# A change to a kernel

A Trainium2 kernel in raw Bass. Each change is traced through the code before it is run; then its result is given, and at the end why.

## The inputs

From the reference program:

~~~python
D_MODEL = 1024
BATCH = 1
SEQ = 256
DEPTH = 1
N_META = 16
EPS = 1e-6
SB_HEADS = 8
SB_HEAD_DIM = D_MODEL // 16
SB_WIDTH = SB_HEADS * SB_HEAD_DIM
SB_BLOCK = 128
GLA_HEADS = 4
GLA_DV = D_MODEL // 8
GLA_DK = GLA_DV // 2
GLA_WIDTH = GLA_HEADS * GLA_DV
GLA_KW = GLA_HEADS * GLA_DK
GLA_GATE_RANK = 16
GLA_TAU = 16.0
GLA_CHUNK = 64
MIX_WIDTH = SB_WIDTH + GLA_WIDTH
IN_SPLITS = [SB_WIDTH, SB_WIDTH, SB_WIDTH, GLA_KW, GLA_KW, GLA_WIDTH, GLA_WIDTH, GLA_GATE_RANK]
IN_COLS = sum(IN_SPLITS)
PEER_HEADS = 8
PEER_NKEYS = 128
PEER_TOPK = 16
PEER_QDIM = 128
PEER_HALF = PEER_QDIM // 2
N_EXPERTS = PEER_NKEYS * PEER_NKEYS
PEER_BLOCK = 256
N_HEADS = 8
HEAD_DIM = 128
ATTN_WIDTH = N_HEADS * HEAD_DIM
N_IDX_HEADS = 8
IDX_DIM = 64
TOPK_MAX = 256
CONV_WIDTH = D_MODEL
CONV_K = 3
D_FF = ((8 * D_MODEL // 3 + 255) // 256) * 256
Q_BLOCK = 128
IDX_SCALE = (N_IDX_HEADS ** -0.5) * (IDX_DIM ** -0.5)
PROJ_WIDTH = int(sum(_PROJ_SIZES))
_drawn_inputs = setup_inputs
def setup_inputs(seed=0):
    out = dict(first_inputs(seed))
    for name, value in second_inputs(seed + 1).items():
        if name != "x":
            out[name + "_2"] = value
    return out
def setup_inputs(seed=0):
    import zlib
    import numpy as np
    out = dict(_drawn_inputs(seed))
    spreads = {}
    factors = {'norm_ffn_g_2': 4.068, 'norm_final_g_2': 2.824}
    for name, (base, spread) in spreads.items():
        noise = np.random.default_rng([zlib.crc32(name.encode()), seed]).standard_normal(out[name].shape)
        drawn = base * np.exp(spread * noise) if base else spread * noise
        out[name] = __import__('jax').numpy.asarray(drawn.astype(out[name].dtype))
    for name, factor in factors.items():
        out[name] = (out[name] * factor).astype(out[name].dtype)
    return out
~~~

## The kernel

This version passes the check below. Parts that the changes do not touch are left out, as marked.

~~~python
import math
from contextlib import ExitStack
import numpy as np
import concourse.bass as bass
from concourse import mybir
F32 = mybir.dt.float32
F32R = mybir.dt.float32r
BF16 = mybir.dt.bfloat16
U32 = mybir.dt.uint32
ALU = mybir.AluOpType
ACT = mybir.ActivationFunctionType
AX = mybir.AxisListType
P = 128
D = 1024
C = D // P
META = 16
REAL = 256
T = META + REAL
EPS = 1e-6
SB_HEADS, SB_DIM = 8, 64
GLA_HEADS, GLA_DK, GLA_DV = 4, 64, 128
# ... lines 22 to 29 left out
ROW = 2 * D
# ... lines 31 to 34 left out
IDX_HEADS, IDX_DIM = 8, 64
KEEP = min(256, T // 4)
IDX_SCALE = (IDX_HEADS ** -0.5) * (IDX_DIM ** -0.5)
CONV_K = 3
D_FF = ((8 * D // 3 + 255) // 256) * 256
# ... lines 40 to 42 left out
COLS = 128
# ... lines 44 to 51 left out
    first, at = {}, 0
    for name, n in counts:
        first[name] = at
        at += n
    return first, dict(counts), at
FIRST, COUNT, BLOCKS = stages()
SMALL = {}
_at = 0
for _name, _n in (("glr", C * GLA_RANK), ("gate_up", GLA_HEADS * GLA_DK), ("norm1", C), ("norm2", C),
                  ("norm_ffn", C), ("sb_norm", 4),
                  ("gla_norm", 4), ("b_gate", 2), ("conv", CONV_K * C)):
    SMALL[_name] = (_at, _n)
# ... lines 64 to 70 stand in the diff
                  ("w_in_2_values_0", 8), ("w_in_2_features", 44), ("w_in_2_values", 4),
                  ("w_in_2_gates", 16), ("w_conv_out_2", 8), ("w_attn_out_2", 8), ("w_out_2", 8), ("w_gate_up_2", 2 * FF)):
    TILE0[_name] = _at
    _at += _n
BANKS = 4
WORK = 30020
TILES = _at
EARLY_AT, EARLY_STEP = SLOTS // 2 + 42, 10
BANK = [g % 2 if g < TILE0["w_out"] or 0 <= g - TILE0["w_peer_q"] < 8 else g % 2 + 2 if 0 <= g - TILE0["w_in_2_values_0"] < 8
# ... lines 80 to 84 left out
VALUE_AT = [512, 768, 0, 256]
SKIP_2 = [META] * 4 + [META - CONV_K + 1] * 16 + [META] * 8 + [0] * 8 + [META] * 8
PAIR = 2 * META
OWN_FROM = 6
OWN = (0, 5, 10, 15, 20, 26, 32)
def build(nc, stream, rows_dram, small_dram, keys_dram, kiwi_dram, gain_dram, x_dram, gain_rows_dram, meta_2_dram, out_dram):
    with ExitStack() as ctx:
        def sb(name, shape, dt=F32):
            return ctx.enter_context(nc.sbuf_tensor(name, shape, dt))
        def sem(name):
            return ctx.enter_context(nc.semaphore(name))
        ps = ctx.enter_context(nc.psum_tensor("ps", [P, 8, 512], F32))
        work = sb("work", [P, WORK])
        ring = sb("ring", [P, RING, BLOCK])
        res = sb("res", [P, C, T])
        w_hi = sb("w_hi", [P, RING, BLOCK], F32R)
        w_lo = sb("w_lo", [P, RING, BLOCK], F32R)
        x_hi = sb("x_hi", [P, C * T], F32R)
        x_lo = sb("x_lo", [P, C * T], F32R)
        x_peer = sb("x_peer", [P, C * REAL], F32R)
        peer_root = sb("peer_root", [P, 2])
        keys_sb = sb("keys_sb", [P, KEYS_COLS])
        small = sb("small", [P, SMALL_COLS])
        norm1_gain = sb("norm1_gain", [P, C])
        ones = sb("ones", [P, P])
        eps = sb("eps", [P, 1])
        zeros = sb("zeros", [P, P])
        ident = sb("ident", [P, P])
# ... lines 113 to 119 stand in the diff
        spare = sb("spare", [P, 2 * T])
        var, rstd = spare[:, 0:T], spare[:, T:2 * T]
        def tokens_of(x, n):
            return x[:, 0:C * n].rearrange("p (c t) -> p c t", c=C)
        x_parts = {n: (tokens_of(x_hi, n), tokens_of(x_lo, n)) for n in (T, REAL)}
        def view(name):
            at, n = SMALL[name]
            return small[:, at:at + n]
        glr_w = view("glr").rearrange("p (c n) -> p c n", c=C)
# ... lines 129 to 140 left out
        one = carve([("feat", 16 * T), ("ones_t", T), ("vtok", 3 * D), ("kbd", 4 * P), ("vbd", 512),
# ... lines 142 to 147 left out
        at = one_at["mix"]
        for name, n in (("gx", 2 * T), ("dq", 2 * REAL), ("eqm", 2 * REAL), ("eqw", 2 * P), ("km", 2 * PAIR), ("kx", 2 * P)):
# ... lines 150 to 175 left out
        sqh, rh = one["ke"], one["qall"][:, 0:2 * D].rearrange("p (k n) -> p k n", k=2)
# ... lines 177 to 185 left out
        for name, n in (("qp", PH * REAL), ("sc", CHAINS * 2 * NKEYS), ("v", 2 * TOPK), ("cand", SPREAD),
# ... lines 187 to 190 left out
                        ("diag", DIAGS * P), ("product", 2 * D), ("scaled", D), ("normed", D), ("stats", 24)):
# ... lines 192 to 196 left out
        sc = route["sc"].rearrange("p (c n) -> p c n", c=CHAINS)
        diag = route["diag"].rearrange("p (d n) -> p d n", d=DIAGS)
        expert = route["expert"].bitcast(U32)
        two = carve([("feat2", 60 * T), ("v2", D), ("kidup", T), ("wi", 16), ("score", 2 * T),
                     ("rel", 2 * T), ("selb", 2 * T), ("top8", 16), ("vis", 144), ("lm", 2 * T), ("pr", 2 * (META + T)),
                     ("stat", 4 * 16), ("pT", 2 * W), ("ya", C * REAL), ("yc", C * REAL),
                     ("yco", C * REAL)])
        kiwi_w = two["ya"][:, 0:KIWI_COLS].rearrange("p (c n) -> p c n", c=C)
        feat2 = two["feat2"].rearrange("p (n t) -> p n t", n=60)
# ... lines 206 to 211 stand in the diff
        pT = two["pT"].rearrange("p (t n) -> p t n", t=2)
        ya = two["ya"].rearrange("p (c t) -> p c t", c=C)
        yc = two["yc"].rearrange("p (c t) -> p c t", c=C)
        yco = two["yco"].rearrange("p (c t) -> p c t", c=C)
        QI, CU, CC, CB, KF, QF, GA, GB = 0, *range(4, 60, 8)
        ffa = carve([("ffa", FF * REAL), ("sg", 2 * REAL), ("up", 2 * REAL), ("out", 2 * D), ("gain", D), ("final_sq", 2 * D), ("final", 8)])
        hidden = ffa["ffa"].rearrange("p (n t) -> p n t", n=FF)
        sg = ffa["sg"].rearrange("p (n t) -> p n t", n=2)
# ... lines 220 to 225 left out
        landed = [sem(f"landed{i}") for i in range(RING)]
        block_begun, w_hi_ready, w_lo_ready = sem("block_begun"), sem("w_hi_ready"), sem("w_lo_ready")
        x_hi_ready, x_lo_ready = sem("x_hi_ready"), sem("x_lo_ready")
        keys_landed, kiwi_landed = sem("keys_landed"), sem("kiwi_landed")
        x_landed = [sem(f"x_landed{i}") for i in range(4)]
        small_landed, stored = sem("small_landed"), sem("stored")
        zeroed, consts = sem("zeroed"), sem("consts")
        vec_step, act_step, pool_step = sem("vec_step"), sem("act_step"), sem("pool_step")
        tile_ready = sem("tile_ready")
        tile_taken = [sem(f"tile_taken{i}") for i in range(BANKS)]
        squares_ready, folded, sum_ready, root_ready, normed = (
            sem(n) for n in ("squares_ready", "folded", "sum_ready", "root_ready", "normed"))
        glr_ready, glr_taken, gate_logits_ready, gate_biased, gate_soft = (
            sem(n) for n in ("glr_ready", "glr_taken", "gate_logits_ready", "gate_biased",
                             "gate_soft"))
        kbd_ready, z0_ready, z_ready, z_taken, soft_ready, sp_ready, s_ready, d_ready, a_ready = (
            sem(n) for n in ("kbd_ready", "z0_ready", "z_ready", "z_taken", "soft_ready", "sp_ready",
                             "s_ready", "d_ready", "a_ready"))
        vbd_ready, sb_out_ready, sb_mixed, pe_used_sp, sp_hi_ready, sp_lo_ready, exact_ready = (
            sem(n) for n in ("vbd_ready", "sb_out_ready", "sb_mixed", "pe_used_sp", "sp_hi_ready", "sp_lo_ready", "exact_ready"))
        z0_taken, q_zeroed = sem("z0_taken"), sem("q_zeroed")
        k_wide, wide_ready, wide_taken, mix_hi, mix_lo = (
            sem(n) for n in ("k_wide", "wide_ready", "wide_taken", "mix_hi", "mix_lo"))
        head_sq, head_sum, head_logged, head_rooted = (
            sem(n) for n in ("head_sq", "head_sum", "head_logged", "head_rooted"))
        q_exp_in, q_exp, q_decayed, k_exp, k_decayed, k_used = (
            sem(n) for n in ("q_exp_in", "q_exp", "q_decayed", "k_exp", "k_decayed", "k_used"))
        gla_masked, gla_out_ready, silu_ready, gla_mixed = (
            sem(n) for n in ("gla_masked", "gla_out_ready", "silu_ready", "gla_mixed"))
        residual, meta_values_ready = sem("residual"), sem("meta_values_ready")
        key_scores_ready, key_scores_taken, tops_shifted, tops_exp, experts_chosen, gates_ready = (
            sem(n) for n in ("key_scores_ready", "key_scores_taken", "tops_shifted", "tops_exp",
                             "experts_chosen", "gates_ready"))
        row_landed = [sem(f"row_landed{i}") for i in range(ROWS)]
        row_used, dotted, diag_ready, x_turned = (
            sem(n) for n in ("row_used", "dotted", "diag_ready", "x_turned"))
        gains_landed = sem("gains_landed")
        tok_scaled, tok_rooted, tok_kept, tok_normed, tok_turned, kept_turned, tok_squared, raw_squared = (
            sem(n) for n in ("tok_scaled", "tok_rooted", "tok_kept", "tok_normed", "tok_turned", "kept_turned", "tok_squared", "raw_squared"))
        early_hi, early_lo, xn_copied = sem("early_hi"), sem("early_lo"), sem("xn_copied")
        peer_hi, peer_lo, gained = sem("peer_hi"), sem("peer_lo"), sem("gained")
        peer_squared, peer_folded, peer_summed, peer_logged, peer_rooted, mix_lo_read = (
            sem(n) for n in ("peer_squared", "peer_folded", "peer_summed", "peer_logged", "peer_rooted", "mix_lo_read"))
        norm1_landed = sem("norm1_landed")
        meta_hi, meta_lo, glr_gained = sem("meta_hi"), sem("meta_lo"), sem("glr_gained")
        kiwi_ready, kiwi_taken, idx_ready, idx_taken = (
            sem(n) for n in ("kiwi_ready", "kiwi_taken", "idx_ready", "idx_taken"))
        logits_ready, masked_ready, probs_ready, probs_scaled, probs_turned, turned_taken = (
            sem(n) for n in ("logits_ready", "masked_ready", "probs_ready", "probs_scaled",
                             "probs_turned", "turned_taken"))
# ... lines 276 to 282 stand in the diff
            sem(n) for n in ("gain_landed", "down_ready", "final_step", "final_rooted", "out_ready"))
        X_MIX = 1
        X_CONV, X_ATTN = X_MIX + 1, X_MIX + 2
        HIDDEN0 = 2 * (X_ATTN + 1)
        AT_MIXED, AT_FFN = C, 2 * C
        def split_hi(act, b, turn=None):
            if b >= BLOCKS:
                return
            t, k = (0, b % RING) if turn is None else (turn, b % RING)
# ... lines 292 to 294 left out
            nc.scalar.activation(w_hi[:, k, :], ring[:, k, :], ACT.Copy).then_inc(w_hi_ready, 1)
# ... lines 296 to 302 left out
        def operand_hi(act, n, src, ready, value, each=1, halves=(0, 1), parts=None):
            parts = parts or x_parts[src.shape[2]]
            for half in halves:
# ... lines 306 to 308 left out
                nc.scalar.activation(parts[0][:, c, :], src[:, c, :], ACT.Copy).then_inc(x_hi_ready, 1)
# ... lines 310 to 369 left out
        def _(pool):
            g = nc.gpsimd
            for tile, value in ((ones[:, :], 1.0), (eps[:, :], EPS), (one["ones_t"], 1.0), (zeros[:, :], 0.0), (ident[:, :], 0.0),
# ... lines 373 to 379 left out
            g.affine_select(out=ident[:, :], in_=ident[:, :], compare_op=ALU.not_equal, fill=1.0, base=0,
# ... lines 381 to 383 left out
            v = one["rep"][0:PAIR, :].rearrange("p (h m) -> p h m", m=META)
# ... lines 385 to 394 left out
                                    pattern=[[1, n]], channel_multiplier=-1).then_inc(consts, 1)
            for n, (name, groups, size, inner) in enumerate((("bdtri", 8, META, META), ("blk64", 2, 64, 64),
                                                             ("bdm", 8, META, 64))):
                v = one[name].rearrange("p (g n) -> p g n", g=groups)
                g.affine_select(out=v, in_=v, compare_op=ALU.is_ge, fill=0.0, base=size - 1,
                                pattern=[[size, groups], [0, inner]],
                                channel_multiplier=-1).then_inc(pool_step, 1)
                pool.wait_ge(pool_step, n + 2)
                g.affine_select(out=v, in_=v, compare_op=ALU.is_ge, fill=0.0, base=0,
# ... lines 404 to 409 stand in the diff
                elif n == 8 or n % TOPK == 0:
                    pool.wait_ge(experts_chosen, n // TOPK + 2)
                if n >= ROWS:
                    pool.wait_ge(row_used, n - ROWS + 1)
                g.indirect_dma_start(
                    out=gathered[:, n % ROWS, :], out_offset=None, in_=rows_dram,
                    in_offset=bass.IndirectOffsetOnAxis(ap=expert[:, n:n + 1], axis=0)
                ).then_inc(row_landed[n % ROWS], 16)
            pool.wait_ge(dotted, SLOTS)
            g.memset(two["vis"], 0.0).then_inc(pool_step, 1)
# ... lines 420 to 425 stand in the diff
                g.tensor_tensor(yco[:, n, :], yco[:, n, :], feat2[:, GB + n, META:],
                                ALU.mult).then_inc(conv_gated, 1)
        QUERY_AT = {5: 6, 6: 14, 7: 22}
        AHEAD_AT = {8: 48, 9: 52}
        CONSTS = 12
        GLR_AFTER = 4
        @block.tensor
        def _(pe):
            mm = nc.tensor.matmul
# ... lines 435 to 476 left out
            def value_tile(b, g, j, first=0):
# ... lines 478 to 483 left out
                for c in range(C):
                    hi = w_hi[:, k:k + 2, c * P:(c + 1) * P]
                    lo = w_lo[:, k:k + 2, c * P:(c + 1) * P]
                    if j == 0:
                        i = mm(out[0:PAIR], x_meta[:, c, :, :], hi, start=c == 0, stop=False)
# ... lines 489 to 492 left out
                    if j == 0:
                        i = last = mm(out[0:PAIR], x_meta[:, c, :, :], lo, start=False, stop=c == C - 1)
# ... lines 495 to 527 left out
            def wide_scores():
                pe.wait_ge(q_decayed, 6)
                pe.wait_ge(k_wide, 3)
                for j in range(2):
                    mm(ps[:, 4, REAL * j:REAL * j + REAL], kx[:, j, :], qw[:, j, :, :, :], start=True, stop=True)
                    last = mm(ps[0:PAIR, 6 + j, :], km[:, j, :, :], qm[:, j, :, :, :], start=True, stop=True)
# ... lines 534 to 563 left out
            def suffix_sums(h):
# ... lines 565 to 579 left out
                mm(ps[:, 7, P:2 * P], ones[:, 0:P], sp_[:, h % 2, 2 * P:W], start=False, stop=True,
                   skip_group_check=True).then_inc(s_ready, 1)
# ... lines 582 to 587 left out
            def meta_values(half):
# ... lines 589 to 593 left out
                cols = slice(256 * half, 256 * half + 256)
                mm(ps[:, 5, cols], one["rep"][0:PAIR, :], vtok[0:PAIR, 0, cols], start=True,
                   stop=True).then_inc(meta_values_ready, 1)
            def gla_values():
                tiles_are_taken(pe, TILE0["w_in_values"] + 6)
                pe.wait_ge(gla_masked, 4)
                for h in range(GLA_HEADS):
                    o = ps[:, 2 + h // 2, 256 * (h % 2):256 * (h % 2) + 256]
                    cols = slice(512 + GLA_DV * h, 512 + GLA_DV * h + GLA_DV)
                    mm(o, vtok[:, 1, cols], A[:, h, 0:2 * P], start=True, stop=False)
                    mm(o[:, P:2 * P], vtok[:, 2, cols], A[:, h, 2 * P:W], start=False, stop=False)
                    last = mm(o, vtok[0:PAIR, 0, cols], A0[0:PAIR, h, :], start=False, stop=True)
# ... lines 606 to 612 left out
            def sb_values(half):
# ... lines 614 to 619 left out
                for h in range(4 * half, 4 * half + 4):
                    o = ps[64 * (h % 2):64 * (h % 2) + 64, 4 + h // 4, 256 * (h // 2 % 2):256 * (h // 2 % 2) + 256]
                    cols = slice(64 * h, 64 * h + 64)
                    i = mm(o, vtok[:, 1, cols], zm[:, h, 0:2 * P], start=True, stop=False)
                    if h in (4, 5):
                        i.then_inc(block_begun, 1)
                    mm(o[:, P:2 * P], vtok[:, 2, cols], zm[:, h, 2 * P:W], start=False, stop=False)
                    last = mm(o, one["vbd"][:, cols], zm[:, 8, 0:2 * P], start=False, stop=True)
# ... lines 628 to 691 left out
            def turn_tokens(t, bank):
                for c in range(C):
                    last = nc.tensor.transpose(ps[:, bank + c // 4, P * (c % 4):P * (c % 4) + P],
                                               xn2[:, c, P * t:P * t + P], ident[:, :])
# ... lines 696 to 728 left out
            def sum_squares():
                pe.wait_ge(peer_folded, 1)
                for t in range(2):
                    last = mm(ps[:, 7, t:t + 1], var[:, P * t:P * t + P], ones[:, 0:1], start=t == 0, stop=True,
                              skip_group_check=True)
# ... lines 734 to 738 left out
            def open_rows(t):
                for c in range(C):
                    mm(ps[:, Y_BANK[t] + c // 4, P * (c % 4):P * (c % 4) + P],
                       res[:, c, META + P * t:META + P * t + P], ident[:, :], start=c % 4 == 0, stop=False,
                       skip_group_check=True)
            def add_row(n):
                t, k = n // (SLOTS // 2), n % (SLOTS // 2)
                pe.wait_ge(diag_ready, n + 1)
                for j in range(2):
                    last = mm(ps[:, Y_BANK[t] + j, :], diag[:, n % DIAGS, :],
                              gathered[:, n % ROWS, D + 512 * j:D + 512 * j + 512],
                              start=False, stop=k == SLOTS // 2 - 1, skip_group_check=True)
                last.then_inc(row_used, 1)
            def turn_normed(half, at):
                pe.wait_ge(tok_normed, at)
                for c in range(4 * half, 4 * half + 4):
                    last = nc.tensor.transpose(ps[:, 6 + half, P * (c % 4):P * (c % 4) + P],
                                               route["normed"][:, P * c:P * c + P], ident[:, :])
                last.then_inc(tok_turned, 1)
            def turn_meta():
# ... lines 759 to 761 left out
                for c in range(C):
                    last = nc.tensor.transpose(ps[:, 6, META * c:META * c + META],
                                               route["normed"][0:META, P * c:P * c + P], ident[0:META, 0:META])
                last.then_inc(tok_turned, 1)
            def turn_kept(t):
                pe.wait_ge(tok_kept, t + 1)
                for c in range(C):
                    last = nc.tensor.transpose(ps[:, KEPT_BANK[t] + c // 4, P * (c % 4):P * (c % 4) + P],
                                               route["scaled"][:, P * c:P * c + P], ident[:, :])
# ... lines 771 to 812 left out
                if 0 <= m < 6 * EARLY_STEP and m % EARLY_STEP == 0:
                    t = m // EARLY_STEP
                    value_tile(FIRST["w_in_2_values_0"] + t // 2 * 2, TILE0["w_in_2_values_0"] + t, t % 2,
                               0 if t % 2 else 2 if t else 1)
            for t in (6, 7):
                value_tile(FIRST["w_in_2_values_0"] + 6, TILE0["w_in_2_values_0"] + t, t % 2, 0 if t % 2 else 2)
            def open_sums(chunks):
                for c in chunks:
                    tile_is_taken(pe, TILE0["w_out_2"] + c)
# ... lines 822 to 828 stand in the diff
                k = b % RING
                hi, lo = (x_hi[:, at:at + P] for at in (2 * k * REAL + P * t, (2 * k + 1) * REAL + P * t))
                first = None
                for x, w in ((hi, w_hi), (hi, w_lo), (lo, w_hi)):
                    for j in halves:
                        last = mm(ps[:, 4 + 2 * t + j, :], x, w[:, k, 512 * j:512 * j + 512],
                                  start=False, stop=True, skip_group_check=True)
                        first = last if first is None else first
                return first, last
            pe.wait_ge(early_hi, 3)
            pe.wait_ge(early_lo, 3)
            for half in range(2):
                turn_normed(half, 4 + half)
            b0, g0 = FIRST["w_in_2_features"], TILE0["w_in_2_features"]
            for n in range(4):
                column_block(b0 + n, g0 + n, T, operand=X_MIX if n == 0 else None, skip=SKIP_2[n], owed=n == 0)
                if n == 0:
                    turn_kept(1)
            xn = tokens_of(sq_late, T)
            pe.wait_ge(kiwi_landed, 16)
# ... lines 849 to 859 stand in the diff
                if n % 2 == 0:
# ... lines 861 to 867 stand in the diff
                rows = slice(64 * (h % 2), 64 * (h % 2) + 64)
                mm(ps[:, 4 + n % 2, 0:seen], feat2[rows, QI + h // 2, META + P * t:META + P * t + P],
                   two["kidup"][rows, 0:seen], start=True, stop=True).then_inc(idx_ready, 1)
            for n in range(3, 11, 2):
                with pe.Fori(n, n + 2) as i:
                    for k in range(RING):
                        column_block(b0 + k, g0 + k, T, i, i, skip=SKIP_2[n * RING])
            value_blocks("w_in_2_values", (2,))
            def attention_scores(n):
# ... lines 877 to 882 left out
            def attention_turn(n):
# ... lines 884 to 889 left out
                last = nc.tensor.transpose(turned[0:PAIR, 0:P], p[:, 0:PAIR], ident[:, :])
                for c in range(t + 1):
                    last = nc.tensor.transpose(turned[:, P * (c + 1):P * (c + 2)],
                                               p[:, PAIR + P * c:PAIR + P * (c + 1)], ident[:, :])
                last.then_inc(probs_turned, 1)
            def attention_values(n):
                t, h = n // 8, n % 8
                pe.wait_ge(turned_taken, n + 1)
                if n >= 8 and n % 4 == 0:
# ... lines 899 to 911 stand in the diff
                    column_block(b0 + n, g0 + n, T, owed=n == 0, skip=META)
                else:
                    column_block(FIRST["w_conv_out_2"] + n - 16, TILE0["w_conv_out_2"] + n - 16, REAL,
                                 operand=X_CONV if n == 16 else None)
                if n == 0:
                    tiles_are_taken(pe, g0)
                if n >= 2:
                    attention_values(n - 2)
                if 1 <= n < 17:
# ... lines 921 to 952 left out
        def _(act):
# ... lines 954 to 962 left out
            def root(k):
# ... lines 964 to 967 left out
                link(a(rstd[:, 0:n], ps[:, norm_bank(k), 0:n], ACT.Ln, scale=1.0 / D, bias=eps[:, 0:1]))
                a(rstd[:, 0:n], rstd[:, 0:n], ACT.Exp, scale=-0.5).then_inc(root_ready, 1)
            def take(g, out, tokens, turn=0, rows=P):
                act.wait_ge(tile_ready, turn + g + 1)
                a(out, bank_of(g)[0:rows, 0:tokens], ACT.Copy).then_inc(tile_taken[BANK[g]], 1)
# ... lines 973 to 989 left out
            def gate_softness():
                act.wait_ge(gate_biased, 2)
                link(a(gl, gx, ACT.Abs))
                link(a(gl, gl, ACT.Exp, scale=-1.0))
                a(gl, gl, ACT.Ln, bias=1.0).then_inc(gate_soft, 1)
            def decays():
# ... lines 996 to 1002 left out
                for j in range(2):
                    a(km[:, j, 0, :], bcum[:, j, 0:META], ACT.Exp, scale=-1.0, bias=bcum[:, j, META - 1:META])
                for j in range(2):
                    i = a(kx[:, j, :], bcum[:, j, META:META + P], ACT.Exp, scale=-1.0,
                          bias=bcum[:, j, META + P - 1:META + P])
                i.then_inc(q_exp, 1)
            def own_decay(n):
# ... lines 1010 to 1014 left out
                a(ke[:, n % KEY_BUFS, :], bcum[:, j, at:at + P], ACT.Exp, scale=-1.0,
                  bias=bcum[:, j, mid:mid + 1]).then_inc(k_exp, 1)
            def take_wide():
                act.wait_ge(wide_ready, 1)
                for j in range(2):
                    a(A[:, 2 * j:2 * j + 2, P:2 * P].rearrange("p e (i s) -> p e i s", s=SUB),
                      ps[:, 4, REAL * j:REAL * j + REAL].rearrange("p (i e s) -> p e i s", e=2, s=SUB),
                      ACT.Copy).then_inc(wide_taken, 1)
                    a(A0[0:PAIR, 2 * j:2 * j + 2, :].rearrange("p e (i s) -> p e i s", s=SUB),
                      ps[0:PAIR, 6 + j, :].rearrange("p (i e s) -> p e i s", e=2, s=SUB),
                      ACT.Copy).then_inc(wide_taken, 1)
            a(x_meta[:, :, 0, :], tokens_of(sq1, T)[:, :, 0:META], ACT.Copy).then_inc(meta_hi, 1)
# ... lines 1027 to 1039 left out
            def softness(n, cols):
# ... lines 1041 to 1046 left out
                s = soft[:, n % 2, 0:cols]
                link(a(s, zm[:, n, 0:cols], ACT.Abs))
                link(a(s, s, ACT.Exp, scale=-1.0))
                a(s, s, ACT.Ln, bias=1.0).then_inc(soft_ready, 1)
            def sums_hi(n):
# ... lines 1052 to 1054 left out
                a(sp_hi[:, n % 2, :], sp_[:, n % 2, :], ACT.Copy).then_inc(sp_hi_ready, 1)
            def weights(n, cols):
                act.wait_ge(d_ready, n + 1)
                a(zm[:, n, 0:cols], zm[:, n, 0:cols], ACT.Exp).then_inc(a_ready, 1)
# ... lines 1059 to 1061 left out
            def head_root(k, part, src, width):
                act.wait_ge(head_sum, k + 1)
                a(part, src, ACT.Ln, scale=1.0 / width, bias=eps[:, 0:1]).then_inc(head_logged, 1)
                act.wait_ge(head_logged, k + 1)
                a(part, part, ACT.Exp, scale=-0.5).then_inc(head_rooted, 1)
            def two_banks(x):
                return x.rearrange("p (b n) -> p b n", b=2)
            def mixed_hi(c, ready, at):
                act.wait_ge(ready, at)
                a(x_parts[REAL][0][:, c, :], mix[:, c, :], ACT.Copy).then_inc(mix_hi, 1)
            for s in range(16):
# ... lines 1073 to 1076 left out
                else:
# ... lines 1078 to 1081 left out
                    if n % 2 == 0:
                        cols = VALUE_AT[n // 3]
                        rows = P if n % 3 else PAIR
                        take(TILE0["w_in_values"] + n, vtok[0:rows, n % 3, cols:cols + 2 * COLS], 2 * COLS, rows=rows)
# ... lines 1086 to 1100 left out
            def query_hi(n):
                tile_is_taken(act, TILE0["w_out"] + n)
                a(peer_x[0][:, n, :], res[:, n, META:], ACT.Copy,
                  scale=small[:, gain2 + n:gain2 + n + 1]).then_inc(peer_hi, 1)
# ... lines 1105 to 1137 left out
            def take_scores(h):
                act.wait_ge(key_scores_ready, h + 1)
                a(sc[:, h:h + 9:8, :].rearrange("p t (x k) -> p t x k", x=2),
                  ps[:, 4:6, REAL * (h % 2):REAL * (h % 2) + REAL].rearrange("p x (t k) -> p t x k", t=2),
                  ACT.Copy).then_inc(key_scores_taken, 1)
            def take_query(h):
                take(TILE0["w_peer_q"] + h, qp[:, h, :], REAL)
            def gain_tokens(begin, end):
                for c in range(begin, end):
                    a(tokens_of(sq1, REAL)[:, c, :], res[:, c, META:], ACT.Copy,
                      scale=small[:, gain2 + c:gain2 + c + 1]).then_inc(gained, 1)
            def top_exp(c):
# ... lines 1150 to 1153 left out
                a(g, g, ACT.Exp, scale=peer_root[:, t:t + 1],
# ... lines 1155 to 1165 left out
            a(peer_root[:, :], ps[:, 7, 0:2], ACT.Ln, scale=1.0 / D, bias=eps[:, 0:1]).then_inc(peer_logged, 1)
            act.wait_ge(peer_logged, 1)
            a(peer_root[:, :], peer_root[:, :], ACT.Exp, scale=-0.5).then_inc(peer_rooted, 1)
# ... lines 1169 to 1173 left out
            def coefficient(n):
                act.wait_ge(dotted, n + 1)
                t = n // (SLOTS // 2)
                link(a(route["gelu"][:, n:n + 1], route["dot"][:, n:n + 1], ACT.Gelu, scale=peer_root[:, t:t + 1]))
                if n % TOPK == 0:
                    act.wait_ge(gates_ready, n // TOPK + 1)
                link(a(route["coef"][:, n:n + 1], route["gelu"][:, n:n + 1], ACT.Copy,
                       scale=route["gate"][:, n:n + 1]))
                if n >= DIAGS:
                    act.wait_ge(row_used, n - DIAGS + 1)
                a(diag[:, n % DIAGS, :], ident[:, :], ACT.Copy,
                  scale=route["coef"][:, n:n + 1]).then_inc(diag_ready, 1)
            stats = route["stats"].rearrange("p (t k) -> p t k", t=3)
            def token_squares(t):
                if t:
                    act.wait_ge(row_used, SLOTS)
                    a(gathered[:, 0, 0:512], ps[:, 5, :], ACT.Square, scale=D ** -0.5,
# ... lines 1191 to 1194 left out
                    link(a(gathered[:, 0, 512:D], ps[:, 4, :], ACT.Square, scale=D ** -0.5,
# ... lines 1196 to 1198 left out
                squared = route["sc"][:, 2 * NKEYS:2 * NKEYS + D]
                link(a(squared.rearrange("p (b n) -> p b n", b=2), ps[:, (2, 4)[t]:(2, 4)[t] + 2, :],
                       ACT.Square, scale=D ** -0.5, accum_out=stats[:, t, 0:1]))
            def first_root(t):
                link(a(stats[:, t, 2:3], stats[:, t, 0:1], ACT.Ln, bias=stats[:, 2, 3:4] if t else eps[:, 0:1]))
                link(a(stats[:, t, 3:4], stats[:, t, 2:3], ACT.Exp, scale=-1.0))
                link(a(stats[:, t, 4:5], stats[:, t, 2:3], ACT.Copy, scale=-0.5))
            def second_root(t):
                act.wait_ge(tok_squared, t + 1)
                link(a(stats[:, t, 5:6], stats[:, t, 1:2], ACT.Ln, scale=stats[:, t, 3:4], bias=eps[:, 0:1]))
                a(stats[:, t, 6:7], stats[:, t, 5:6], ACT.Exp, scale=-0.5,
                  bias=stats[:, t, 4:5]).then_inc(tok_rooted, 1)
                a(stats[:, t, 7:8], stats[:, t, 2:3], ACT.Exp, scale=-0.5).then_inc(tok_rooted, 1)
            def meta_root():
                act.wait_ge(gains_landed, 32)
                link(a(route["sc"][0:META, 2 * NKEYS + D:2 * NKEYS + 2 * D], meta_tok[:, :], ACT.Square, scale=D ** -0.5,
                       accum_out=stats[0:META, 2, 0:1]))
                link(a(stats[0:META, 2, 2:3], stats[0:META, 2, 0:1], ACT.Ln, bias=eps[0:META, 0:1]))
                a(stats[0:META, 2, 6:7], stats[0:META, 2, 2:3], ACT.Exp, scale=-0.5).then_inc(tok_rooted, 1)
# ... lines 1218 to 1223 left out
            def part_hi(at, half, tokens, signal):
                src, c = turned_part(half, tokens)
                act.wait_ge(tok_turned, at)
                a(x_parts[T][0][:, c, tokens], src, ACT.Copy).then_inc(signal, 1)
            def part_copy(half, tokens, signal, at):
                act.wait_ge(signal, at)
                src, c = turned_part(half, tokens)
                a(xn_late[:, c, tokens], src, ACT.Copy).then_inc(xn_copied, 1)
            def early_values(t):
                rows, cols = (P if t % 2 else PAIR), slice(2 * COLS * (t // 2), 2 * COLS * (t // 2) + 2 * COLS)
                take(TILE0["w_in_2_values_0"] + t, v2[t % 2][0:rows, cols], 2 * COLS, rows=rows)
            act.wait_ge(consts, CONSTS)
            for n in range(SLOTS):
# ... lines 1237 to 1266 left out
                elif n == SLOTS // 2 + 31:
                    part_copy(0, slice(0, META), early_lo, 3)
                    act.wait_ge(xn_copied, 3)
                    a(x_meta[:, :, 0, :], xn_late[:, :, 0:META], ACT.Copy).then_inc(meta_hi, 1)
# ... lines 1271 to 1281 left out
            act.dma_start(two["ya"][:, 0:KIWI_COLS], kiwi_dram).then_inc(kiwi_landed, 16)
# ... lines 1283 to 1289 left out
                part_copy(half, slice(META + P, T), x_lo_ready, 2 * X_MIX + half + 1)
            ahead(b0 + 1)
            for t in (6, 7):
                early_values(t)
            sq = tokens_of(sq_late, T)
            sq_r = tokens_of(sq_late, REAL)
            for n in range(4):
                if n > 1:
                    ahead(b0 + n)
# ... lines 1299 to 1310 stand in the diff
                        ahead(b0 + k, i)
                        skip = SKIP_2[n * RING]
                        take(g0 + k, feat2[:, i * RING + k, skip:], T - skip, i * RING)
            value_tiles("w_in_2_values", v2[2])
            stat = two["stat"]
            def probs(n):
                seen = META + P * (n // 8 + 1)
                act.wait_ge(masked_ready, n + 1)
                if n >= 2:
# ... lines 1320 to 1322 left out
            def turned(n):
# ... lines 1324 to 1327 left out
                link(a(pT[0:PAIR, n % 2, 0:P], ps[0:PAIR, 5, 0:P], ACT.Copy))
                end = P * (t + 2)
                a(pT[:, n % 2, P:end], ps[:, 5, P:end], ACT.Copy).then_inc(turned_taken, 1)
            def outputs(n):
                t, q = n // 2, n % 2
                act.wait_ge(attn_ready, 4 * (n + 1))
                a(ya[:, 4 * q:4 * q + 4, P * t:P * t + P],
                  ps[:, 6 + n % 2, :].rearrange("p (h m) -> p h m", h=4), ACT.Copy).then_inc(attn_taken, 1)
# ... lines 1336 to 1365 left out
            for n in range(8):
# ... lines 1367 to 1369 left out
                a(x_parts[REAL][0][:, n, :], ya[:, n, :], ACT.Copy).then_inc(peer_hi, 1)
            split_hi(act, b + 11)
            b, gain_at = FIRST["w_out_2"], SMALL["norm_ffn"][0]
            for n in range(8):
# ... lines 1374 to 1376 left out
                a(peer_x[0][:, n, :], res[:, n, META:], ACT.Copy,
                  scale=small[:, gain_at + n:gain_at + n + 1]).then_inc(peer_hi, 1)
# ... lines 1379 to 1396 left out
            def row_operand(src, b, turn=None):
                k = b % RING
                a(x_hi[:, 2 * k * REAL:(2 * k + 1) * REAL], src, ACT.Copy).then_inc(x_hi_ready, 1)
# ... lines 1400 to 1414 left out
            a(final_rstd[:, 0:1], final_sum[:, 0:1], ACT.Ln, scale=1.0 / D, bias=eps[:, 0:1]).then_inc(final_step, 1)
            act.wait_ge(final_step, 2)
            a(final_rstd[:, 0:1], final_rstd[:, 0:1], ACT.Exp, scale=-0.5).then_inc(final_rooted, 1)
# ... lines 1418 to 1420 left out
            a(half_mean, half_sum, ACT.Identity, scale=1.0 / D, bias=eps[:, 0:1]).then_inc(final_step, 1)
# ... lines 1422 to 1424 left out
            a(final_rstd[:, 1:2], final_sum[:, 1:2], ACT.Ln, scale=1.0 / D, bias=half_mean).then_inc(final_step, 1)
            act.wait_ge(final_step, 5)
            a(final_rstd[:, 1:2], final_rstd[:, 1:2], ACT.Exp, scale=-0.5).then_inc(final_rooted, 1)
            act.wait_ge(final_rooted, 2)
            act.wait_ge(half_gained, 1)
            a(out_tok[:, 1, 0:512], out_tok[:, 1, 0:512], ACT.Copy, scale=final_rstd[:, 1:2]).then_inc(half_ready, 1)
        @block.vector
        def _(dve):
# ... lines 1433 to 1498 left out
            def decayed_queries():
                dve.wait_ge(q_zeroed, 1)
# ... lines 1501 to 1528 left out
            def own_masks():
                dve.wait_ge(consts, CONSTS)
                dve.wait_ge(k_used, 2 * SUBS)
                for j in range(2):
                    for half in range(2):
                        cols = slice(2 * P * half, 2 * P * half + P)
                        tt(A[:, 2 * j:2 * j + 2, cols].rearrange("p e (i s) -> p e i s", s=SUB),
                           ps[:, 2 + j, REAL * half:REAL * half + REAL].rearrange("p (i e s) -> p e i s", e=2, s=SUB),
                           one["keep"][:, cols].rearrange("p (i s) -> p i s", s=SUB).unsqueeze(1).broadcast_to(
# ... lines 1538 to 1564 left out
            def softplus(n, cols):
# ... lines 1566 to 1568 left out
                stt(sp_[:, n % 2, 0:cols], zm[:, n, 0:cols], 0.0, soft[:, n % 2, 0:cols], ALU.max,
# ... lines 1570 to 1576 left out
            def log_weight(n, cols):
                dve.wait_ge(s_ready, n + 1)
                bank = 4 if n == 8 else 7
                tt(zm[:, n, 0:cols], zm[:, n, 0:cols], ps[:, bank, 0:cols], ALU.subtract).then_inc(d_ready, 1)
            def meta_value_blocks(half):
                cols = slice(256 * half, 256 * half + 256)
                dve.wait_ge(meta_values_ready, half + 1)
                tt(one["vbd"][:, cols], ps[:, 5, cols], one["bdm"][:, cols], ALU.mult).then_inc(vbd_ready, 1)
# ... lines 1585 to 1607 left out
            for s in range(16):
# ... lines 1609 to 1612 left out
                else:
# ... lines 1614 to 1617 left out
                    if n % 2:
                        cols = VALUE_AT[n // 3]
                        rows = P if n % 3 else PAIR
                        take(TILE0["w_in_values"] + n, vtok[0:rows, n % 3, cols:cols + 2 * COLS], 2 * COLS, rows=rows)
# ... lines 1622 to 1765 left out
            def dot(n):
# ... lines 1767 to 1773 left out
                v.tensor_tensor_reduce(
                    R["product"][:, D * (n % 2):D * (n % 2) + D], gathered[:, n % ROWS, 0:D],
# ... lines 1776 to 1798 left out
            def scale_sums(t):
                dve.wait_ge(row_used, SLOTS // 2 * (t + 1))
                dve.wait_ge(gains_landed, 32)
                if t:
                    for half in range(2):
                        if half:
                            dve.wait_ge(raw_squared, 1)
                        cols = slice(512 * half, 512 * half + 512)
                        tt(R["scaled"][:, cols], ps[:, 4 + half, :], gain_f[:, cols], ALU.mult).then_inc(tok_scaled, 1)
# ... lines 1808 to 1810 left out
            def square_scaled(t):
                dve.wait_ge(tok_scaled, 2 * t + 1)
                v.tensor_tensor_reduce(R["normed"], R["scaled"], R["scaled"], 1.0 / D, 0.0, ALU.mult, ALU.add,
                                       stats[:, t, 1:2]).then_inc(tok_squared, 1)
            def norm_tokens(t):
                dve.wait_ge(tok_rooted, (2, 4)[t])
                for half in range(2):
                    cols = slice(512 * half, 512 * half + 512)
                    stt(R["normed"][:, cols], R["scaled"][:, cols], stats[:, t, 6:7], gain_mix[:, cols], ALU.mult,
# ... lines 1820 to 1886 left out
            ahead(FIRST["w_in_2_values_0"] + 6)
            b0, g0 = FIRST["w_in_2_features"], TILE0["w_in_2_features"]
            for half in range(2):
                part_lo(half, slice(META + P, T), x_hi_ready, 2 * X_MIX + half + 1, x_lo_ready)
            ahead(FIRST["w_in_2_values_0"] + 7)
            ahead(b0)
            keep_tokens(1)
            ahead(b0 + 1)
            for half in range(2):
# ... lines 1896 to 1902 stand in the diff
                for h in range(IDX_HEADS):
                    n = 8 * t + h
                    if n % 2 == 0 and n:
                        ahead(b0 + 4 + n // 2)
                    dve.wait_ge(idx_ready, n + 1)
                    out = score[:, t, 0:seen] if h == 0 else rel[:, n % 2, 0:seen]
                    ts(out, ps[:, 4 + n % 2, 0:seen], 0.0, two["wi"][:, n:n + 1], ALU.max,
                       ALU.mult).then_inc(idx_taken, 1)
                    dve.wait_ge(idx_taken, n + 1)
# ... lines 1912 to 1914 left out
                link(tt(part, part, two["vis"], ALU.add))
            top8 = two["top8"]
            b = b0 + 12
            for t in range(2):
# ... lines 1919 to 1929 left out
                link(tt(part, part, two["vis"], ALU.add))
# ... lines 1931 to 1947 left out
            value_tiles("w_in_2_values", v2[2])
            stat = two["stat"]
# ... lines 1950 to 1959 left out
            def scale_probs(n):
# ... lines 1961 to 1963 left out
                link(ts(pr[:, n % 2, 0:META], pr[:, n % 2, META:PAIR], stat[:, 48 + n:49 + n], None, ALU.mult))
# ... lines 1965 to 2083 left out
def kernel(**inputs):
    import concourse.bacc as bacc
    from concourse.bass_utils import run_bass_kernel_spmd
    a = {k: np.asarray(v) for k, v in inputs.items()}
    w1, w2 = a["w_in"][0], a["w_in_2"][0]
    o1 = np.cumsum([0, 512, 512, 512, 256, 256, 512, 512, 16])
    o2 = np.cumsum([0, 1024, 1024, 1024, 512, 64, 8, 1024, 1024, 1024, 1024, 1024])
    def cut(w, o, *ids):
        return np.concatenate([w[:, o[i]:o[i + 1]] for i in ids], axis=1)
    gate = a["w_gate_2"][0].reshape(D, FF // 2, 1, 2 * COLS)
    up = a["w_up_2"][0].reshape(D, FF // 2, 1, 2 * COLS)
    gate_up = np.concatenate([gate, up], axis=2).reshape(D, 2 * D_FF)
    stream = np.concatenate([
# ... lines 2097 to 2109 left out
    ], axis=0)
    assert stream.shape == (BLOCKS, P, BLOCK)
    def features(w):
        return w.reshape(C, P, -1).transpose(1, 0, 2).reshape(P, -1)
    ki, wi = cut(w2, o2, 4), cut(w2, o2, 5)
    keys = np.concatenate([a["sub_keys1"][0].transpose(2, 0, 1), a["sub_keys2"][0].transpose(2, 0, 1)])
    parts = {
        "glr": features(cut(w1, o1, 7)),
        "gate_up": np.concatenate([a["w_gate_up"][0]] * (P // GLA_RANK)),
        "norm1": features(a["norm1_g"][0]), "norm2": features(a["norm2_g"][0]),
        "norm_ffn": features(a["norm_ffn_g_2"][0]),
        "sb_norm": a["sb_norm_g"][0].reshape(4, P).T, "gla_norm": a["gla_norm_g"][0].reshape(4, P).T,
        "b_gate": a["b_gate_up"][0].reshape(2, P).T,
        "conv": a["conv_w_2"][0].reshape(CONV_K * C, P).T,
    }
    small = np.concatenate([parts[k].reshape(P, n) for k, (_, n) in SMALL.items()], axis=1)
# ... lines 2126 to 2132 stand in the diff
              "meta_2": a["meta_tokens_2"],
              "tokens": np.ascontiguousarray(features(tokens.T))}
    nc = bacc.Bacc("TRN2", target_bir_lowering=False, num_devices=1,
                   dynamic_dma_scratch_size=2048)
    dram = {k: nc.dram_tensor(f"in_{k}", v.shape, F32, kind="ExternalInput").ap() for k, v in arrays.items()}
    out = nc.dram_tensor("out_dram", (P, C * REAL), F32, kind="ExternalOutput").ap()
    build(nc, dram["stream"], dram["rows"], dram["small"], dram["keys"], dram["kiwi"], dram["gain"], dram["tokens"], dram["gain_rows"], dram["meta_2"], out)
    r = run_bass_kernel_spmd(nc, [{f"in_{k}": v for k, v in arrays.items()}], core_ids=[0])
    got = r.results[0]["out_dram"]
    return np.ascontiguousarray(got.reshape(P, 2, D).transpose(1, 0, 2)).reshape(1, REAL, D)
~~~

## The check

Each version is built for the chip and then run in the instruction-level simulator with its race detector on. The run must end, and the outputs must be finite and agree with the reference within bounds. A version can fail by a data race, a semaphore race, a deadlock, NaN or inf, wrong values, a read of memory that it has not written, or a refusal by the build. The simulator fills memory that was never written with NaN and refuses most reads of bytes that still belong to an earlier tile. The race detector takes semaphore waits and drains, with what follows from them, as order. Queue order serves between TensorE's matmuls and transposes, except in the row-tile case below; on another engine it does not order a compute instruction's write after an earlier compute instruction's read, whatever the distance. It also counts as data races, when nothing orders them, two engines on one PSUM bank and 32-partition quadrant, reads included; two matmuls from different row tiles of one tiling mode into one bank and quadrant; and two Pool instructions in which different Q7 cores both read or both write the same 16 partitions, the cores being counted from each operand's start partition. A wait on an engine's compute instruction covers its earlier compute instructions. Most reads of SBUF or PSUM bytes last written under another tensor's name are refused, padding included.

## Change 1, to the kernel above

~~~diff
--- before.py
+++ after.py
@@ -64,7 +64,7 @@
     _at += _n
 SMALL_COLS = _at
 KEYS_COLS = PH * NKEYS
-KIWI_COLS = C * (2 * IDX_DIM + IDX_HEADS)
+KIWI_COLS = C * (IDX_DIM + IDX_HEADS)
 TILE0 = {}
 _at = 0
 for _name, _n in (("w_in_features", 16), ("w_in_values", 12), ("w_out", 8), ("w_peer_q", 8),
@@ -113,7 +113,7 @@
         iota = sb("iota", [P, NKEYS])
         gain_rows = sb("gain_rows", [P, 2 * D])
         gain_f, gain_mix = gain_rows[:, 0:D], gain_rows[:, D:2 * D]
-        meta_both = sb("meta_both", [PAIR, D])
+        meta_both = sb("meta_both", [P, D])
         meta_tok = meta_both[0:META, :]
         x_meta_parts = sb("x_meta_parts", [P, C * PAIR], F32R)
         x_meta = x_meta_parts[:, :].rearrange("p (c r m) -> p c r m", c=C, r=2)
@@ -206,6 +206,7 @@
         v2 = (meta_both[:, :], keys_sb[:, :], two["v2"])
         score = two["score"].rearrange("p (t n) -> p t n", t=2)
         rel = two["rel"].rearrange("p (t n) -> p t n", t=2)
+        wi_rows = two["rel"][IDX_DIM:IDX_DIM + IDX_HEADS, 0:REAL]
         selb = two["selb"].rearrange("p (t n) -> p t n", t=2)
         lm = two["lm"].rearrange("p (t n) -> p t n", t=2)
         pr = two["pr"].rearrange("p (t n) -> p t n", t=2)
@@ -276,7 +277,8 @@
         attn_ready, attn_taken, conv_ready, sigmoid_ready, conv_gated, mixed_ready = (
             sem(n) for n in ("attn_ready", "attn_taken", "conv_ready", "sigmoid_ready", "conv_gated",
                              "mixed_ready"))
-        vis_ready = sem("vis_ready")
+        wi_turned, wi_taken = sem("wi_turned"), sem("wi_taken")
+        vis_ready, padded = sem("vis_ready"), sem("padded")
         gate_silu, hidden_ready = sem("gate_silu"), sem("hidden_ready")
         half_squared, half_gained, half_ready = sem("half_squared"), sem("half_gained"), sem("half_ready")
         gain_landed, down_ready, final_step, final_rooted, out_ready = (
@@ -404,6 +406,11 @@
                                 pattern=[[-size, groups], [-1 if name == "bdtri" else 0, inner]],
                                 channel_multiplier=1).then_inc(consts, 1)
             g.memset(one["qall"], 0.0).then_inc(q_zeroed, 1)
+            pool.wait_ge(q_zeroed, 1)
+            g.memset(meta_both[PAIR:2 * PAIR, :], 0.0).then_inc(padded, 1)
+            pool.wait_ge(padded, 1)
+            g.memset(meta_both[2 * PAIR:P, :], 0.0).then_inc(padded, 1)
+            pool.wait_ge(padded, 2)
             for n in range(SLOTS):
                 if n == 0:
                     pool.wait_ge(experts_chosen, 1)
@@ -420,6 +427,11 @@
             pool.wait_ge(pool_step, 5)
             g.affine_select(out=two["vis"], in_=two["vis"], compare_op=ALU.is_ge, fill=NEG, base=META,
                             pattern=[[-1, META + P]], channel_multiplier=1).then_inc(vis_ready, 1)
+            pool.wait_ge(vis_ready, 1)
+            g.memset(pT[PAIR:2 * PAIR, :, 0:P], 0.0).then_inc(padded, 1)
+            pool.wait_ge(padded, 3)
+            g.memset(pT[2 * PAIR:P, :, 0:P], 0.0).then_inc(padded, 1)
+            pool.wait_ge(padded, 4)
             pool.wait_ge(sigmoid_ready, 4)
             for n in range(C):
                 tile_is_taken(pool, TILE0["w_conv_out_2"] + n)
@@ -822,7 +834,7 @@
                     for t in range(2):
                         mm(ps[:, 4 + 2 * t + c // 4, P * (c % 4):P * (c % 4) + P],
                            res[:, c, META + P * t:META + P * t + P], ident[:, :], start=c % 4 == 0, stop=True,
-                           skip_group_check=True)
+                           is_transpose=True, skip_group_check=True)
             def row_tile(b, t, turn=0, n=0, halves=(0, 1)):
                 parts_ready(b, turn)
                 pe.wait_ge(x_lo_ready, turn * RING + (n + 1))
@@ -849,11 +861,7 @@
             pe.wait_ge(xn_copied, 5)
             pe.wait_ge(residual, 4)
             for c in range(C):
-                mm(ps[:, 4, 0:T], kiwi_w[:, c, 0:P], xn[:, c, :], start=c == 0, stop=c == C - 1)
-            for t in range(2):
-                for c in range(C):
-                    last = mm(ps[:, 5, 8 * t:8 * t + 8], xn[:, c, META + P * t:META + P * t + P],
-                              kiwi_w[:, c, P:P + IDX_HEADS], start=c == 0, stop=c == C - 1)
+                last = mm(ps[0:IDX_DIM + IDX_HEADS, 4, 0:T], kiwi_w[:, c, :], xn[:, c, :], start=c == 0, stop=c == C - 1)
             last.then_inc(kiwi_ready, 1)
             for n in range(16):
                 t, h = n // 8, n % 8
@@ -861,7 +869,11 @@
                     column_block(b0 + 4 + n // 2, g0 + 4 + n // 2, T, skip=SKIP_2[4 + n // 2])
                 if n == 0:
                     tiles_are_taken(pe, g0 + 4)
-                    pe.wait_ge(kiwi_taken, 2)
+                    pe.wait_ge(kiwi_taken, 3)
+                    for u in range(2):
+                        last = nc.tensor.transpose(ps[:, 6, IDX_HEADS * u:IDX_HEADS * u + IDX_HEADS], wi_rows[:, P * u:P * u + P],
+                                                   ident[IDX_DIM:IDX_DIM + IDX_HEADS, IDX_DIM:IDX_DIM + IDX_HEADS])
+                    last.then_inc(wi_turned, 1)
                 elif n > 1:
                     pe.wait_ge(idx_taken, n - 1)
                 seen = META + P * (t + 1)
@@ -899,13 +911,14 @@
                     pe.wait_ge(attn_taken, n // 4 - 1)
                 o = ps[:, 6 + n // 4 % 2, P * (h % 4):P * (h % 4) + P]
                 cols = slice(P * h, P * h + P)
-                mm(o, v2[0][:, cols], pT[0:PAIR, n % 2, 0:P], start=True, stop=False)
+                mm(o, v2[0][:, cols], pT[:, n % 2, 0:P], start=True, stop=False)
                 for c in range(t + 1):
                     last = mm(o, v2[1 + c][:, cols], pT[:, n % 2, P * (c + 1):P * (c + 2)], start=False,
                               stop=c == t)
                 last.then_inc(attn_ready, 1)
             b0, g0 = FIRST["w_in_2_gates"], TILE0["w_in_2_gates"]
             pe.wait_ge(idx_taken, 16)
+            pe.wait_ge(padded, 4)
             attention_scores(0)
             for n in range(18):
                 if n < 16:
@@ -1299,12 +1312,16 @@
                 take(g0 + n, feat2[:, n, SKIP_2[n]:], T - SKIP_2[n])
             ahead(b0 + 4)
             act.wait_ge(kiwi_ready, 1)
-            a(two["kidup"], ps[:, 4, 0:T], ACT.Copy).then_inc(kiwi_taken, 1)
-            a(two["wi"], ps[:, 5, 0:16], ACT.Copy, scale=IDX_SCALE).then_inc(kiwi_taken, 1)
+            for half in range(2):
+                a(two["kidup"][IDX_DIM * half:IDX_DIM * half + IDX_DIM, :], ps[0:IDX_DIM, 4, 0:T], ACT.Copy).then_inc(kiwi_taken, 1)
+            a(wi_rows, ps[IDX_DIM:IDX_DIM + IDX_HEADS, 4, META:T], ACT.Copy, scale=IDX_SCALE).then_inc(kiwi_taken, 1)
             for n in range(4, 12):
                 if n > 4:
                     ahead(b0 + n)
                 take(g0 + n, feat2[:, n, SKIP_2[n]:], T - SKIP_2[n])
+                if n == 4:
+                    act.wait_ge(wi_turned, 1)
+                    a(two["wi"], ps[:, 6, 0:2 * IDX_HEADS], ACT.Copy).then_inc(wi_taken, 1)
             for n in range(3, 11, 2):
                 with act.Fori(n, n + 2) as i:
                     for k in range(RING):
@@ -1896,7 +1913,7 @@
                 take_kept(1, half)
             for n in range(2, 5):
                 ahead(b0 + n)
-            dve.wait_ge(kiwi_taken, 2)
+            dve.wait_ge(wi_taken, 1)
             dve.wait_ge(vis_ready, 1)
             for t in range(2):
                 seen = META + P * (t + 1)
@@ -2126,7 +2143,7 @@
     tokens = np.concatenate([a["meta_tokens"], a["x"][0]])
     arrays = {"stream": stream, "rows": np.concatenate([a["expert_u"][0], a["expert_v"][0]], axis=1), "small": np.ascontiguousarray(small),
               "keys": np.ascontiguousarray(keys.reshape(P, -1)),
-              "kiwi": np.ascontiguousarray(features(np.concatenate([ki, ki, wi], axis=1))),
+              "kiwi": np.ascontiguousarray(features(np.concatenate([ki, wi], axis=1))),
               "gain": np.ascontiguousarray(np.broadcast_to(a["norm_final_g_2"], (P, D))),
               "gain_rows": np.ascontiguousarray(np.broadcast_to(
                   np.concatenate([a["norm_f_g"], a["norm_mix_g_2"][0]]), (P, 2 * D))),
~~~

### Trace

**Step 1. The hunks.**
- `KIWI_COLS` goes from 8·136 = 1088 to 8·72 = 576. It sizes `kiwi_w` inside `two["ya"]` and the kiwi DMA.
- `meta_both` goes from 32 to 128 partitions.
- `wi_rows` is new: partitions 64..71 of `two["rel"]`, columns 0..255.
- Semaphores `wi_turned`, `wi_taken` and `padded` are new.
- Pool: two memsets of `meta_both` rows 32..127, later two of `pT` rows 32..127, columns 0..127 of both buffers.
- `open_sums`: the matmul with `ident` gains `is_transpose=True`; banks 4 to 7.
- Index projection: one group into `ps[0:72, 4, 0:272]`; bank 5 is no longer used there.
- PE at n = 0 waits `kiwi_taken` 3, then transposes `wi_rows` into bank 6 twice.
- `attention_values` contracts over 128 partitions instead of 32; PE waits `padded` 4.
- ACT: `kidup` in two copies, `wi_rows`, then `wi` from bank 6. DVE waits `wi_taken` 1.
- Host: `ki` is given once.

**Step 2. Kiwi shapes.** `features` of a 1024×72 array gives [128, 576], equal to `two["ya"][:, 0:KIWI_COLS]`, and the rearrange with c = 8 leaves 72 columns: 64 keys, then 8 weights. Stationary [128, 72] and moving [128, 272] give [72, 272], 1088 bytes in one 2 KiB bank. The group starts at c = 0 and stops at c = 7. Its `last` is the c = 7 matmul, so `kiwi_ready` follows all eight.

**Step 3. The `kidup` copies.** half 0 writes partitions 0..63, half 1 writes 64..127, both from `ps[0:64, 4, 0:T]`. Are all 128 rows written before PE reads them? Each copy increments `kiwi_taken`, the `wi_rows` copy makes it 3, and PE waits for 3. The input starts at partition 0 and the output at 64; each operand names its own partitions through dim 0. Index matmul n = 0 then overwrites bank 4 only after all three reads. The bank is safe.

**Step 4. `wi_rows`, the bytes.** Source `ps[64:72, 4, META:T]` is 8×256 and the destination 8×256. ACT now writes `rel` earlier than DVE used to. Could the route buffers still be live there? ACT first waits `kiwi_ready`, and PE issued that group after `xn_copied` 5 and `residual` 4, and after `turn_kept(1)` and both `turn_normed`. `residual` comes from the kept-token work after the last row sums, so the gathered rows, `scaled` and `normed` are past. The later overwrite is DVE at n = 2, `rel[:, 0, 0:seen]`. That follows `wi_taken`, which follows `wi_turned`, so PE has finished reading. n = 1 writes columns from 272, clear of 0..255.

**Step 5. The transposes.** in is [8, 128] at partition 64, the identity `ident[64:72, 64:72]` also starts at 64, and the output is [128, 8]. u = 0 fills columns 0..7 and u = 1 columns 8..15, so column 8u + h holds head h for token block u. DVE reads `two["wi"][:, n:n+1]` with n = 8t + h: the same layout. `IDX_SCALE` was applied in the earlier copy, once only. Both transposes sit in the same row tile, so they do not conflict in bank 6.

**Step 6. Bank 6 before and after.** Earlier users include `turn_normed(0, ...)` and `turn_meta()`, which write it, and the part copies, which read it. `part_copy` for the last tokens waits `x_lo_ready`, so the DVE low part precedes it, and `xn_copied` 5 covers the copies. PE waits for that before the projection. Then ACT reads columns 0..15 while PE runs index matmuls in banks 4 and 5; tile banks number four (`BANKS = 4`). The next printed write of bank 6 is `attention_values(0)`, after `pe.wait_ge(idx_taken, 16)`. DVE only reaches that past `wi_taken`. Ordered.

**Step 7. Deadlock?** PE at n = 0: block 4, `tiles_are_taken(pe, g0 + 4)`, `kiwi_taken` 3, transposes. ACT before its `wi_turned` wait has done `ahead(b0 + 4)`, the three copies and the take of tile 4. Tile 4's column block precedes the transposes, so no cycle there. DVE used to pass after the copies; now it must wait until PE has run block 4. It has called `ahead(b0 + 4)` before that wait, and its next call, `ahead(b0 + 5)` at n = 2, pairs with PE's block 5 at n = 2. The body of `ahead` is left out, but the pairing holds as printed. No wait on `kiwi_taken` 2 remains in the printed lines.

**Step 8. Index banks.** n = 0 uses rows 0..63 and bank 4; n = 1 rows 64..127 and bank 5; n = 2 again rows 0..63 and bank 4. Row tile and bank go together, and a bank is reused after `idx_taken` n − 1. Bank 5's earlier kept tokens are covered by `residual` 4. Nothing new collides.

**Step 9. Padded `meta_both`.** Rows 0..15 receive `meta_2` by DMA and rows 0..31 the even early value tiles; the memsets touch 32..63 and 64..127, so the bytes are disjoint. Pool waits `q_zeroed` 1, `padded` 1 and `padded` 2 around them, so no two Pool instructions with differing core assignments run unordered. The Bass allocator reserves the same bytes per partition for 32 or 128 rows: no space growth.

**Step 10. Padded `pT`.** The memsets follow `vis_ready`, then `padded` 3 and 4. `turned` writes rows 0..31 of columns 0..127 and all rows from column 128 on, so the zeros survive every n, and rows 0..31 are fresh each time. The sum gains 96 rows of 0 × 0, both operands written and finite. PE's `padded` 4 covers both tensors, before n = 0.

**Step 11. `pT` and older bytes.** Could the route still hold live data under `pT` when Pool reaches it? With `dotted` SLOTS reached, `diag`, `gathered`, `scaled`, `normed` and `stats` may still be in use. `pT` starts at offset 20608 of `two` if carved from 0, and `vis` at 19280. The route's offsets are in lines left out, so this cannot be settled; nothing printed shows an overlap.

**Step 12. `open_sums`.** out = res.T through `ident`, fp32 into fp32 PSUM. `row_tile` then adds with `start=False`: does it find the bits set? The Trainium skill's PSUM page says an fp32 transpose set the bit on its outputs; the exception is for narrower outputs. `start` at c = 0 and c = 4 clears each bank once, and the other chunks have disjoint columns with clear bits, so they overwrite. The sums keep the residual.

**Step 13. Weighing.** Every new wait has its increments, each padding row is zeroed before use, and the layouts agree. The riskiest new access is the Pool memset of `pT`: its readers are closed by `pe.wait_ge(padded, 4)`, its older bytes rest on unseen offsets. If it failed, a data race there would come first. The forecast is a pass.

Verdict before the run: it passes the check (chance of passing: 72 in 100).

### Result

The version passed the check. It also gave the right result on a Trainium2 chip.

## Why change 1 passed

A near version failed with a data race:

~~~text
RaceCondition: Serialization hazard (Pool instruction with Q7 core 0 writing SBUF partitions 64-79 then Pool instruction with Q7 core 4 writing SBUF partitions 64-79): the earlier instruction is Pool instruction #38 and engine Pool is only synchronized with Pool instructions through #37 when the current instruction issues; two Q7 cores both reading, or both writing, the same 16 SBUF partitions at the same time can corrupt data and hang the Pool engine (seen on trn2 hardware). Make the Pool engine wait for the earlier instruction's completion before it issues the current one.
Earlier instruction:
[cut]
~~~

From that version to this one:

~~~diff
--- before.py
+++ after.py
@@ -411,4 +411,5 @@
             pool.wait_ge(padded, 1)
             g.memset(meta_both[2 * PAIR:P, :], 0.0).then_inc(padded, 1)
+            pool.wait_ge(padded, 2)
             for n in range(SLOTS):
                 if n == 0:
@@ -431,4 +432,5 @@
             pool.wait_ge(padded, 3)
             g.memset(pT[2 * PAIR:P, :, 0:P], 0.0).then_inc(padded, 1)
+            pool.wait_ge(padded, 4)
             pool.wait_ge(sigmoid_ready, 4)
             for n in range(C):
@@ -870,5 +872,5 @@
                     pe.wait_ge(kiwi_taken, 3)
                     for u in range(2):
-                        last = nc.tensor.transpose(ps[:, 5, T + IDX_HEADS * (u + 2):T + IDX_HEADS * (u + 3)], wi_rows[:, P * u:P * u + P],
+                        last = nc.tensor.transpose(ps[:, 6, IDX_HEADS * u:IDX_HEADS * u + IDX_HEADS], wi_rows[:, P * u:P * u + P],
                                                    ident[IDX_DIM:IDX_DIM + IDX_HEADS, IDX_DIM:IDX_DIM + IDX_HEADS])
                     last.then_inc(wi_turned, 1)
@@ -1320,5 +1322,5 @@
                 if n == 4:
                     act.wait_ge(wi_turned, 1)
-                    a(two["wi"], ps[:, 5, T + 16:T + 32], ACT.Copy).then_inc(wi_taken, 1)
+                    a(two["wi"], ps[:, 6, 0:2 * IDX_HEADS], ACT.Copy).then_inc(wi_taken, 1)
             for n in range(3, 11, 2):
                 with act.Fori(n, n + 2) as i:
~~~

The place most easily broken is the Pool queue after each new padding memset. By the settled rule, the cores are counted from the operand's start partition. So `g.memset(meta_both[2 * PAIR:P, :], 0.0)` has core 0 on partitions 64-79, while an operand starting at 0 has core 4 there. Pool issues an instruction without waiting for the earlier one to complete, so a semaphore wait or an explicit drain is needed between such a pair.

The message names this pattern: core 0 writing 64-79, then core 4 writing 64-79, with Pool instruction #38 not waited for. The part of it printed here does not name the source lines. Likely #38 is the `meta_both` memset, and the later one is `g.memset(two["vis"], 0.0)`, which starts at partition 0. The near version lacked `pool.wait_ge(padded, 2)`, and the wait on `dotted` evidently did not stand in for it.

It also lacked `pool.wait_ge(padded, 4)`, between the `pT[2 * PAIR:P, :, 0:P]` memset and the `yco` products. The cores pair up in the same way there, but the products also wait on `tile_is_taken(pool, TILE0["w_conv_out_2"] + n)`, and PE issues those blocks after `pe.wait_ge(padded, 4)`, so that pair may be ordered without the added wait. No run shown lacks only that wait. The repair also moves the `wi_rows` transposes from bank 5, which the index matmul at n = 1 writes without a wait on `wi_taken`, to bank 6; the message does not concern that. In this version each padding memset is waited for before Pool issues its next compute instruction, `q_zeroed`, `vis_ready`, `padded` 1 and `padded` 3 covering the earlier pairs.

The trace in hindsight. Step 9 decided it: it names `q_zeroed` 1, `padded` 1 and `padded` 2 as ordering Pool instructions with differing core assignments. Step 10 says "The memsets follow `vis_ready`, then `padded` 3 and 4", which is loose: the first follows `vis_ready`, the second follows `padded` 3, and `padded` 4 is what the second itself completes. Step 10 then uses `padded` 4 only for PE and does not mention the Pool wait on it before `yco`. Steps 4, 6 and 8 lean on left-out lines for `residual`, `xn_copied` and the kept banks. Step 11 left the older bytes under `pT` open; the pass shows no race or refused read there in the simulator. The chip run gave the right result too.

To carry over. When a Pool memset or other Pool compute instruction is added on an operand that starts at a partition other than 0, count its cores from that start and check for a Pool wait on its completion before the next Pool instruction that touches the same partitions with other cores, however far down the queue.
